# A change to a kernel

A Trainium2 kernel in Tile. Each change is traced through the code before it is run; then its result is given, and at the end why.

## The inputs

From the reference program:

~~~python
D_MODEL = 1024
BATCH = 1
SEQ = 2048
DEPTH = 1
GRID_W = 64
CTX_LEN = 256
D_MIX = D_MODEL
F_WIDTH = D_MIX // 4
N_FGROUPS = 4
FGROUP_DIM = F_WIDTH // N_FGROUPS
SSD_WIDTH = D_MIX - F_WIDTH
SSD_HEAD_DIM = 64
SSD_HEADS = SSD_WIDTH // SSD_HEAD_DIM
SSD_GROUPS = 4
HEADS_PER_GROUP = SSD_HEADS // SSD_GROUPS
D_STATE = 128
BC_WIDTH = SSD_GROUPS * D_STATE
CONV_DIM = SSD_WIDTH + 2 * BC_WIDTH
D_CONV = 7
CHUNK = 128
XBC_OFF = F_WIDTH + SSD_WIDTH
IN_WIDTH = XBC_OFF + CONV_DIM + 2 * SSD_HEADS
D_FF = -(-8 * D_MODEL // (3 * 256)) * 256
N_MOD = 6
EPS = 1e-6
kernel_name = 'fourier_ssd_hybrid_prefix_block'
_drawn_inputs = setup_inputs
def setup_inputs(seed: int = 0) -> dict:
    key = jax.random.key(seed)
    ks = jax.random.split(key, 24)
    nrm = lambda k, shape, fan_in: jax.random.normal(k, shape, jnp.float32) * fan_in ** -0.5
    gain = lambda k, n: 1.0 + 0.05 * jax.random.normal(k, (DEPTH, n), jnp.float32)
    dt0 = jnp.exp(jax.random.uniform(ks[10], (DEPTH, 2, SSD_HEADS), jnp.float32)
                  * (math.log(0.1) - math.log(0.001)) + math.log(0.001))
    return {
        'x': jax.random.normal(ks[0], (BATCH, SEQ, D_MODEL), jnp.float32),
        'c': jax.random.normal(ks[1], (BATCH, D_MODEL), jnp.float32),
        'ctx': jax.random.normal(ks[2], (BATCH, CTX_LEN, D_MODEL), jnp.float32),
        'c_ctx': jax.random.normal(ks[3], (D_MODEL,), jnp.float32),
        'w_ada': nrm(ks[4], (DEPTH, D_MODEL, N_MOD * D_MODEL), D_MODEL),
        'b_ada': 0.01 * jax.random.normal(ks[5], (DEPTH, N_MOD * D_MODEL), jnp.float32),
        'g_pre_mix': gain(ks[6], D_MODEL),
        'g_post_mix': gain(ks[7], D_MODEL),
        'g_pre_ffn': gain(ks[8], D_MODEL),
        'g_post_ffn': gain(ks[9], D_MODEL),
        'w_in': nrm(ks[11], (DEPTH, D_MODEL, IN_WIDTH), D_MODEL),
        'conv_w': nrm(ks[12], (DEPTH, CONV_DIM, D_CONV), D_CONV),
        'conv_b': 0.01 * jax.random.normal(ks[13], (DEPTH, CONV_DIM), jnp.float32),
        'dt_bias': dt0 + jnp.log(-jnp.expm1(-dt0)),
        'a_log': jnp.log(jax.random.uniform(ks[14], (DEPTH, 2, SSD_HEADS), jnp.float32, 1.0, 16.0)),
        'd_skip': 1.0 + 0.1 * jax.random.normal(ks[15], (DEPTH, SSD_HEADS), jnp.float32),
        'g_ssd': gain(ks[16], SSD_WIDTH),
        'w_out': nrm(ks[17], (DEPTH, D_MIX, D_MODEL), D_MIX),
        'w_gate': nrm(ks[18], (DEPTH, D_MODEL, D_FF), D_MODEL),
        'w_up': nrm(ks[19], (DEPTH, D_MODEL, D_FF), D_MODEL),
        'w_down': nrm(ks[20], (DEPTH, D_FF, D_MODEL), D_FF),
    }
def setup_inputs(seed=0):
    import zlib
    import numpy as np
    out = dict(_drawn_inputs(seed))
    spreads = {}
    factors = {'ctx': 5.439, 'c_ctx': 3.494, 'b_ada': 3.351, 'conv_b': 8.0, 'd_skip': 27.769}
    for name, (base, spread) in spreads.items():
        noise = np.random.default_rng([zlib.crc32(name.encode()), seed]).standard_normal(out[name].shape)
        drawn = base * np.exp(spread * noise) if base else spread * noise
        out[name] = __import__('jax').numpy.asarray(drawn.astype(out[name].dtype))
    for name, factor in factors.items():
        out[name] = (out[name] * factor).astype(out[name].dtype)
    return out
~~~

## The kernel

This version passes the check below.

~~~python
import math
from contextlib import ExitStack
import numpy as np
import concourse.bass as bass
import concourse.tile as tile
from concourse import mybir
from concourse._compat import with_exitstack
F32 = mybir.dt.float32
F32R = mybir.dt.float32r
BF16 = mybir.dt.bfloat16
I32 = mybir.dt.int32
AF = mybir.ActivationFunctionType
ALU = mybir.AluOpType
PSUM = bass.MemoryType.PSUM
DRAM = bass.MemoryType.DRAM
P = 128
D = 1024
KD = D // P
SEQ = 2048
CTX = 256
NCH = SEQ // P
HALF = 1024
ROW = 64
UF0, Z0, X0, B0, C0, DT0 = 0, 256, 1024, 1792, 2304, 2816
XB, BB, CB, ZB = 6, 4, 4, 6
NH = 12
HD = 64
NG = 4
HPG = 3
GW = HPG * HD
DFF = 2816
NF = DFF // P
EPS = 1e-6
BIG = 3.0e38
def shape_constants():
    i = np.arange(P)
    le = (i[:, None] <= i[None, :]).astype(np.float32)
    ge = np.ascontiguousarray(le.T)
    ident = np.eye(P, dtype=np.float32)
    mask = [np.where(m > 0, np.float32(BIG), np.float32(-BIG)).astype(np.float32) for m in (le, ge)]
    fold = np.zeros((P, 24), np.float32)
    fold[:24] = np.eye(24)
    fold[24:48] = np.eye(24)
    dft1 = np.zeros((2, HD, 2, 2, HD))
    f = np.arange(HD)
    ang = 2 * np.pi * ((f[:, None] * f[None, :]) % HD) / HD
    s = 1.0 / math.sqrt(SEQ * HD)
    for g in range(2):
        dft1[g, :, 0, g, :] = np.cos(ang) * s
        dft1[g, :, 1, g, :] = -np.sin(ang) * s
    dft1 = dft1.reshape(P, 4 * HD).astype(np.float32)
    k_c = np.concatenate([ident, le, ge, mask[0], mask[1], fold, dft1], axis=1)
    n1 = np.arange(P)[:, None, None, None]
    p = np.arange(4)[None, :, None, None]
    q = np.arange(4)[None, None, :, None]
    l1 = np.arange(P)[None, None, None, :]
    a2 = 2 * np.pi * ((n1 * (16 * l1 + p + 4 * q)) % SEQ) / SEQ
    k_f = np.stack([np.cos(a2), np.sin(a2)], axis=3).astype(np.float32)
    return {"k_c": np.ascontiguousarray(k_c), "k_f": np.ascontiguousarray(k_f)}
@with_exitstack
def fourier_ssd_block(ctx, tc, a, dbg=None):
    nc = tc.nc
    V, S, G, T = nc.vector, nc.scalar, nc.gpsimd, nc.tensor
    dma = nc.sync.dma_start
    stop_after = (dbg or {}).get("stop")
    x_d = a["x"].rearrange("b t d -> (b t) d")
    ctx_d = a["ctx"].rearrange("b t d -> (b t) d")
    w_in = a["w_in"].rearrange("l (k p) c -> p (l k) c", p=P)
    w_ada = a["w_ada"].rearrange("l d c -> (l d) c")
    w_out = a["w_out"].rearrange("l d c -> (l d) c")
    w_gate = a["w_gate"].rearrange("l (k p) c -> p (l k) c", p=P)
    w_up = a["w_up"].rearrange("l (k p) c -> p (l k) c", p=P)
    w_down = a["w_down"].rearrange("l d c -> (l d) c")
    out_d = a["out"].rearrange("b t d -> (b t) d")
    cp = ctx.enter_context(tc.tile_pool(name="cp", bufs=1))
    dp = ctx.enter_context(tc.tile_pool(name="dp", bufs=1, space=DRAM))
    pm = ctx.enter_context(tc.tile_pool(name="pm", bufs=2, space=PSUM))
    px = {}
    ap = ctx.enter_context(tc.tile_pool(name="ap", bufs=6))
    wp = ctx.enter_context(tc.tile_pool(name="wp", bufs=2))
    def mm(tag="tx"):
        return (pm if tag == "mm" else px["p"]).tile([P, 2, 512], F32, tag=tag, name=tag)
    def act(dt, w=512):
        return ap.tile([P, KD, w], dt, tag="act", name="act")
    def scratch(name, shape):
        return dp.tile(shape, F32, tag=name, name=name)
    def wsplit(src, shape):
        raw = wp.tile(shape, F32, tag="raw", name="raw", bufs=4)
        dma(raw, src)
        hi = wp.tile(shape, F32R, tag="hi", name="hi")
        S.copy(hi, raw)
        lo = wp.tile(shape, F32R, tag="lo", name="lo")
        V.tensor_tensor(lo, raw, hi.bitcast(F32), op=ALU.subtract)
        return hi, lo
    def rsqrt_cols(pool, ssq, n, scale):
        ms = pool.tile([P, n], F32, tag="rq_ms", name="rq_ms")
        V.tensor_scalar(ms, ssq, scale, EPS, ALU.mult, ALU.add)
        ih = pool.tile([P, n], I32, tag="rq_ih", name="rq_ih")
        V.tensor_scalar(ih, ms.bitcast(I32), 1, None, ALU.logical_shift_right)
        yi = pool.tile([P, n], I32, tag="rq_yi", name="rq_yi")
        V.tensor_scalar(yi, ih, -1, 0x5F3759DF, ALU.mult, ALU.add)
        V.tensor_scalar(ms, ms, -0.5, None, ALU.mult)
        y = yi.bitcast(F32)
        for it in range(3):
            t = pool.tile([P, n], F32, tag="rq_t", name="rq_t")
            V.tensor_tensor(t, y, y, op=ALU.mult)
            V.tensor_tensor(t, t, ms, op=ALU.mult)
            yn = pool.tile([P, n], F32, tag="rq_y", name="rq_y")
            V.scalar_tensor_tensor(yn, t, 1.5, y, ALU.add, ALU.mult)
            y = yn
        return y
    kc = cp.tile([P, 5 * P + 24 + 256], F32, name="kc")
    nc.scalar.dma_start(kc, a["k_c"])
    ident = kc[:, 0:P]
    tri = (kc[:, P : 2 * P], kc[:, 2 * P : 3 * P])
    mask = (kc[:, 3 * P : 4 * P], kc[:, 4 * P : 5 * P])
    fold = kc[0:48, 5 * P : 5 * P + 24]
    dft1 = kc[:, 5 * P + 24 :]
    ones = cp.tile([P, P], F32, name="ones")
    V.memset(ones, 1.0)
    p1s = ExitStack()
    p1 = p1s.enter_context(tc.tile_pool(name="p1", bufs=2))
    px["p"] = p1s.enter_context(tc.tile_pool(name="px1", bufs=2, space=PSUM))
    crow = p1.tile([16, P], F32, tag="v", name="crow")
    dma(crow[0:8, :], a["c"].rearrange("b (k p) -> (b k) p", p=P))
    dma(crow[8:16, :], a["c_ctx"].rearrange("(k p) -> k p", p=P))
    S.activation(crow, crow, AF.Silu)
    pt = mm()
    T.transpose(pt[:, 0, 0:16], crow, ident[0:16, 0:16])
    ccol = cp.tile([P, 16], F32, name="ccol")
    V.tensor_copy(ccol, pt[:, 0, 0:16])
    ccol2 = ccol.rearrange("p (j k) -> p k j", j=2)
    vrow = p1.tile([28, P], F32, tag="v", name="vrow")
    nc.scalar.dma_start(vrow[0:8, :], a["g_pre_mix"].rearrange("l (k p) -> (l k) p", p=P))
    nc.scalar.dma_start(vrow[8:14, :], a["g_ssd"].rearrange("l (k p) -> (l k) p", p=P))
    nc.scalar.dma_start(vrow[14:28, :], a["conv_b"].rearrange("l (k p) -> (l k) p", p=P))
    pt = mm()
    T.transpose(pt[:, 0, 0:28], vrow, ident[0:28, 0:28])
    vcol = cp.tile([P, 28], F32, name="vcol")
    V.tensor_copy(vcol, pt[:, 0, 0:28])
    gpre, gssd, convb = vcol[:, 0:8], vcol[:, 8:14], vcol[:, 14:28]
    convw = cp.tile([P, 14, 7], F32, name="convw")
    nc.scalar.dma_start(convw, a["conv_w"].rearrange("l (j p) k -> p (l j) k", p=P))
    dtb = cp.tile([P, 24], F32, name="dtb")
    nc.scalar.dma_start(dtb, a["dt_bias"].rearrange("l d h -> (l d h)").partition_broadcast(P))
    aneg = cp.tile([P, 24], F32, name="aneg")
    nc.scalar.dma_start(aneg, a["a_log"].rearrange("l d h -> (l d h)").partition_broadcast(P))
    S.activation(aneg, aneg, AF.Exp)
    V.tensor_scalar(aneg, aneg, -1.0, None, ALU.mult)
    dsk = cp.tile([P, NH], F32, name="dsk")
    nc.scalar.dma_start(dsk, a["d_skip"].rearrange("l h -> (l h)").partition_broadcast(P))
    bada = ap.tile([2, 2 * D], F32, name="bada", tag="act")
    nc.scalar.dma_start(bada, a["b_ada"].rearrange("l c -> (l c)")[0 : 2 * D].partition_broadcast(2))
    pa = [mm(), mm()]
    for kb in range(KD):
        wa = ap.tile([P, 2 * D], F32, tag="act", name="wa")
        dma(wa, w_ada[kb * P : (kb + 1) * P, 0 : 2 * D])
        for n in range(4):
            T.matmul(pa[n // 2][0:2, n % 2, :], ccol2[:, kb, :], wa[:, n * 512 : (n + 1) * 512],
                     start=kb == 0, stop=kb == KD - 1)
    mrow = ap.tile([2, 2 * D], F32, name="mrow", tag="act")
    for i in range(2):
        V.tensor_tensor(mrow[:, i * D : (i + 1) * D], pa[i][0:2].rearrange("p a b -> p (a b)"),
                        bada[:, i * D : (i + 1) * D], op=ALU.add)
    pt = mm()
    for j in range(16):
        T.transpose(pt[:, 0, 2 * j : 2 * j + 2], mrow[:, j * P : (j + 1) * P], ident[0:2, 0:2])
    shc = cp.tile([P, 2, 8], F32, name="shc")
    scc = cp.tile([P, 2, 8], F32, name="scc")
    ptv = pt[:, 0, 0:32].rearrange("p (m k s) -> p m s k", m=2, s=2)
    for s in range(2):
        V.tensor_copy(shc[:, s, :], ptv[:, 0, s, :])
        V.scalar_tensor_tensor(scc[:, s, :], ptv[:, 1, s, :], 1.0, gpre, ALU.add, ALU.mult)
    mods_d = [scratch(f"mod{i}", [1, D]) for i in range(4)]
    def ada_steps():
        for i in range(4):
            acc = p1.tile([P, D], F32, tag="adacc", name="adacc", bufs=1)
            for kb in range(KD):
                wa = wp.tile([P, D], F32, tag="raw", name="adaw", bufs=4)
                dma(wa, w_ada[kb * P : (kb + 1) * P, (2 + i) * D : (3 + i) * D])
                if kb == 0:
                    G.tensor_scalar(acc, wa, ccol[:, kb : kb + 1], None, ALU.mult)
                else:
                    G.tensor_scalar(wa, wa, ccol[:, kb : kb + 1], None, ALU.mult)
                    G.tensor_tensor(acc, acc, wa, op=ALU.add)
                yield
            ps = mm()
            for n in range(2):
                T.matmul(ps[0:1, n, :], ones[:, 0:1], acc[:, n * 512 : (n + 1) * 512], start=True, stop=True)
            br = wp.tile([1, D], F32, tag="raw", name="br", bufs=4)
            dma(br, a["b_ada"][:, (2 + i) * D : (3 + i) * D])
            V.tensor_tensor(br, br, ps[0:1].rearrange("p a b -> p (a b)"), op=ALU.add)
            if i != 1:
                gr = wp.tile([1, D], F32, tag="raw", name="gr", bufs=4)
                dma(gr, a[{0: "g_post_mix", 2: "g_pre_ffn", 3: "g_post_ffn"}[i]])
                if i == 2:
                    V.scalar_tensor_tensor(br, br, 1.0, gr, ALU.add, ALU.mult)
                else:
                    V.tensor_tensor(br, br, gr, op=ALU.mult)
            dma(mods_d[i], br)
            yield
    def prep(pool, src, n, hi, lo, scol, shcol, rstd=None, psum=mm):
        w = n * P
        xt = []
        if rstd is None:
            ssq = pool.tile([P, 4], F32, tag="ssq", name="ssq")
        for t in range(n):
            xx = pool.tile([P, D], F32, tag="xt", name="xt", bufs=4)
            dma(xx, src[t] if isinstance(src, list) else src[t * P : (t + 1) * P, :])
            xt.append(xx)
            if rstd is None:
                jk = pool.tile([P, D], BF16, tag="v", name="junk")
                S.activation(jk, xx, AF.Square, accum_out=ssq[:, t : t + 1])
        if rstd is None:
            rstd = rsqrt_cols(pool, ssq[:, 0:n], n, 1.0 / D)
        for t in range(n):
            V.tensor_scalar(xt[t], xt[t], rstd[:, t : t + 1], None, ALU.mult)
        for kp in range(KD // 2):
            ps = psum()
            for kk in range(2):
                k = 2 * kp + kk
                for t in range(n):
                    T.transpose(ps[:, kk, t * P : (t + 1) * P], xt[t][:, k * P : (k + 1) * P], ident)
            for kk in range(2):
                k = 2 * kp + kk
                v = pool.tile([P, 512], F32, tag="v", name="v")
                S.activation(v[:, 0:w], ps[:, kk, 0:w], AF.Identity, bias=shcol[:, k : k + 1], scale=scol[:, k : k + 1])
                V.tensor_copy(hi[:, k, 0:w], v[:, 0:w])
                V.tensor_tensor(lo[:, k, 0:w], v[:, 0:w], hi[:, k, 0:w].bitcast(F32), op=ALU.subtract)
    acs = cp.tile([P, NCH, 24], F32, name="acs")
    eacs = cp.tile([P, NCH, 24], F32, name="eacs")
    dts = cp.tile([P, NCH, 24], F32, name="dts")
    scs = cp.tile([P, NCH + 2, 24], F32, name="scs")
    hdec = cp.tile([P, NCH + 2, 24], F32, name="hdec")
    acs_d = [scratch(f"acsd{h}", [8 * 24, P]) for h in range(2)]
    xtok_d = [scratch(f"xtok{h}", [8 if h < 2 else 2, P, XB * P]) for h in range(3)]
    btok_d = [scratch(f"btok{h}", [8 if h < 2 else 2, P, BB * P]) for h in range(3)]
    bT_d = [scratch(f"bT{h}", [BB, P, HALF]) for h in range(2)]
    cT_d = [scratch(f"cT{h}", [CB, P, HALF]) for h in range(2)]
    szT_d = [scratch(f"szT{h}", [ZB, P, HALF]) for h in range(2)]
    ufT_d = [[scratch(f"ufT{h}{j}", [P, HALF]) for j in range(2)] for h in range(2)]
    fT_d = [scratch(f"fT{j}", [P, SEQ]) for j in range(2)]
    hin_d = [scratch(f"hin{c}", [P, NH * HD]) for c in range(NCH)]
    def project(w, acts):
        hi, lo = w
        ps = mm("mm")
        for i, (xh, xl, n) in enumerate(acts):
            for k in range(KD):
                for j, (wt, xx) in enumerate(((hi, xh), (hi, xl), (lo, xh))):
                    T.matmul(ps[:, i, 0:n], wt[:, k, :], xx[:, k, 0:n],
                             start=k == 0 and j == 0, stop=k == KD - 1 and j == 2)
        return ps.rearrange("p a b -> p (a b)")
    def dt_section(acts, sec):
        nch = 8 if sec < 2 else 2
        c0 = 8 * sec
        n24 = nch * 24
        raw = p1.tile([P, KD, 24], F32, tag="v", name="dtraw")
        dma(raw, w_in[:, :, DT0 : DT0 + 24])
        w48 = p1.tile([P, KD, 48], F32R, tag="w48", name="w48", bufs=1)
        S.copy(w48[:, :, 0:24], raw)
        V.tensor_tensor(w48[:, :, 24:48], raw, w48[:, :, 0:24].bitcast(F32), op=ALU.subtract)
        ps = mm()
        for i, (xh, xl, n) in enumerate(acts):
            for k in range(KD):
                full = (w48[:, k, :], xh[:, k, 0:n], 48)
                part = (w48[:, k, 0:24], xl[:, k, 0:n], 24)
                for j, (wt, xx, m) in enumerate((full, part) if k == 0 else (part, full)):
                    T.matmul(ps[0:m, i, 0:n], wt, xx, start=k == 0 and j == 0, stop=k == KD - 1 and j == 1)
        sb = p1.tile([48, HALF], F32, tag="tok", name="dt_sb")
        S.copy(sb[:, 0 : nch * P], ps[0:48].rearrange("p a b -> p (a b)")[:, 0 : nch * P])
        pt = mm()
        for t in range(nch):
            T.matmul(pt[:, 0, t * 24 : (t + 1) * 24], sb[:, t * P : (t + 1) * P], fold, start=True, stop=True)
        def tl(nm):
            return p1.tile([P, 192], F32, tag="dt_" + nm, name="dt_" + nm, bufs=1)[:, 0:n24]
        def b24(t):
            return t.unsqueeze(1).to_broadcast([P, nch, 24])
        def v3(t):
            return t.rearrange("p (c h) -> p c h", h=24)
        v, u, z, q = tl("v"), tl("u"), tl("z"), tl("q")
        V.tensor_tensor(v3(v), v3(pt[:, 0, 0:n24]), b24(dtb), op=ALU.add)
        V.scalar_tensor_tensor(u, v, -1.0, v, ALU.mult, ALU.max)
        S.activation(u, u, AF.Sigmoid, scale=-1.0)
        V.tensor_scalar(z, u, -1.0, 2.0, ALU.mult, ALU.add)
        V.reciprocal(z, z)
        V.tensor_tensor(z, u, z, op=ALU.mult)
        V.tensor_tensor(u, z, z, op=ALU.mult)
        V.tensor_scalar(q, u, 1.0 / 17, None, ALU.mult)
        for m in (15, 13, 11, 9, 7, 5, 3):
            V.scalar_tensor_tensor(q, q, 1.0 / m, u, ALU.add, ALU.mult)
        V.scalar_tensor_tensor(q, q, 1.0, z, ALU.add, ALU.mult)
        V.tensor_scalar(v, v, 0.0, None, ALU.max)
        if sec < 2:
            dt = dts[:, c0 : c0 + nch, :].rearrange("p c h -> p (c h)")
        else:
            dt = tl("z2")
        V.scalar_tensor_tensor(dt, q, 2.0, v, ALU.mult, ALU.add)
        da = tl("da")
        V.tensor_tensor(v3(da), v3(dt), b24(aneg), op=ALU.mult)
        ps = mm()
        for d in range(2):
            T.matmul(v3(ps[:, 0, 0:n24])[:, :, d * NH : (d + 1) * NH], tri[d], v3(da)[:, :, d * NH : (d + 1) * NH],
                     start=True, stop=True)
        T.matmul(ps[:, 1, 0:n24], ones, da, start=True, stop=True)
        ac = acs[:, c0 : c0 + nch, :].rearrange("p c h -> p (c h)") if sec < 2 else tl("q")
        V.tensor_copy(ac, ps[:, 0, 0:n24])
        V.tensor_tensor(z, ps[:, 1, 0:n24], ac, op=ALU.subtract)
        S.activation(z, z, AF.Exp)
        V.tensor_tensor(scs[:, c0 : c0 + nch, :].rearrange("p c h -> p (c h)"), z, dt, op=ALU.mult)
        S.activation(hdec[:, c0 : c0 + nch, :].rearrange("p c h -> p (c h)"), ps[:, 1, 0:n24], AF.Exp)
        if sec < 2:
            S.activation(eacs[:, c0 : c0 + nch, :].rearrange("p c h -> p (c h)"), ac, AF.Exp)
            pt = mm()
            at = p1.tile([96, 2, P], F32, tag="v", name="dt_at")
            for i in range(2):
                T.transpose(pt[0:96, i, 0:P], ac[:, i * 96 : (i + 1) * 96], ident)
            V.tensor_copy(at, pt[0:96, :, 0:P])
            dma(acs_d[sec].rearrange("(i r) q -> r i q", i=2), at)
    def conv(ps, n, row, j):
        u = p1.tile([P, HALF], F32, tag="u", name="u")[:, 0:n]
        S.copy(u, ps[:, 0:n])
        acc = p1.tile([P, HALF], F32, tag="acc", name="acc")[:, 0:n]
        V.tensor_scalar(acc, u, convw[:, j, 3:4], convb[:, j : j + 1], ALU.mult, ALU.add)
        ur = u.rearrange("p (r c) -> p r c", c=row)
        ar = acc.rearrange("p (r c) -> p r c", c=row)
        for k in (2, 4, 1, 5, 0, 6):
            off = k - 3
            w = row - abs(off)
            o, i = max(0, -off), max(0, off)
            V.scalar_tensor_tensor(ar[:, :, o : o + w], ur[:, :, i : i + w], convw[:, j, k : k + 1],
                                   ar[:, :, o : o + w], ALU.mult, ALU.add)
        S.activation(acc, acc, AF.Silu)
        return acc
    def to_tokens(acc, n, dst, j):
        nt = n // P
        pt = mm()
        ptf = pt.rearrange("p a b -> p (a b)")
        for t in range(nt):
            T.transpose(ptf[:, t * P : (t + 1) * P], acc[:, t * P : (t + 1) * P], ident)
        st = p1.tile([P, HALF], F32, tag="tok", name="tok")[:, 0:n]
        S.copy(st, ptf[:, 0:n])
        dma(dst.rearrange("t p c -> p t c")[:, :, j * P : (j + 1) * P], st.rearrange("p (t c) -> p t c", c=P))
    def column_block(kind, j, sec, ps):
        n = CTX if sec == 2 else HALF
        row = CTX if sec == 2 else ROW
        if kind == "x":
            to_tokens(conv(ps, n, row, j), n, xtok_d[sec], j)
        elif kind == "B":
            acc = conv(ps, n, row, XB + j)
            to_tokens(acc, n, btok_d[sec], j)
            if sec < 2:
                dma(bT_d[sec][j], acc)
        elif kind == "C":
            dma(cT_d[sec][j], conv(ps, n, row, XB + BB + j))
        elif kind == "z":
            sz = p1.tile([P, HALF], F32, tag="tok", name="sz")
            S.activation(sz, ps, AF.Silu)
            dma(szT_d[sec][j], sz)
        elif kind == "u":
            uf = p1.tile([P, HALF], F32, tag="tok", name="uf")
            S.copy(uf, ps)
            dma(ufT_d[sec][j], uf)
    off = {"u": UF0, "z": Z0, "x": X0, "B": B0, "C": C0}
    def wide(ps):
        return ps[:, :, 0 : 2 * GW]
    def wide_sb(t):
        return t.rearrange("p (a b) -> p a b", a=2)
    def hb(t, n=HD):
        return t.unsqueeze(2).to_broadcast([P, t.shape[1], n])
    def heads(t):
        return t.rearrange("p (h e) -> p h e", e=HD)
    def chunk_state(pool, ci, d, xt, bt, h_prev, tag, nb=2, inplace=False):
        xd = pool.tile([P, NH * HD], F32, tag="xd", name="xd")
        V.tensor_tensor(heads(xd), heads(xt), hb(scs[:, ci, d * NH : (d + 1) * NH]), op=ALU.mult)
        ps = mm()
        for g in range(NG):
            T.matmul(ps[:, g // 2, (g % 2) * GW : (g % 2 + 1) * GW], bt[:, g * P : (g + 1) * P],
                     xd[:, g * GW : (g + 1) * GW], start=True, stop=True)
        h = h_prev if inplace else pool.tile([P, NH * HD], F32, tag=tag, name=tag, bufs=nb)
        if h_prev is None:
            V.tensor_copy(wide_sb(h), wide(ps))
        else:
            V.tensor_tensor(heads(h), heads(h_prev), hb(hdec[:, ci, d * NH : (d + 1) * NH]), op=ALU.mult)
            V.tensor_tensor(wide_sb(h), wide(ps), wide_sb(h), op=ALU.add)
        return h
    hstate = {"f": None, "b": None}
    hbfin_d = scratch("hbfin", [P, NH * HD])
    def load_tok(pool, c):
        sec, i = (2, c - NCH) if c >= NCH else divmod(c, 8)
        xt = pool.tile([P, NH * HD], F32, tag="l_x", name="l_x")
        dma(xt, xtok_d[sec][i])
        bt = pool.tile([P, BB * P], F32, tag="l_b", name="l_b")
        dma(bt, btok_d[sec][i])
        return xt, bt
    def scan_context():
        t16 = load_tok(p1, NCH)
        t17 = load_tok(p1, NCH + 1)
        hf = chunk_state(p1, NCH, 0, *t16, None, "h")
        hstate["f"] = chunk_state(p1, NCH + 1, 0, *t17, hf, "h")
        h = chunk_state(p1, NCH + 1, 1, *t17, None, "hc", 1)
        h = chunk_state(p1, NCH, 1, *t16, h, "hc", 1, True)
        dma(hbfin_d, h)
    def scan_forward(c):
        dma(hin_d[c], hstate["f"])
        if c < NCH - 1:
            hstate["f"] = chunk_state(p1, c, 0, *load_tok(p1, c), hstate["f"], "h")
    def butterfly(dst, src, pool):
        s = pool[:, 0:2, :]
        d = pool[:, 2:4, :]
        V.tensor_tensor(s, src[:, 0:2, :], src[:, 2:4, :], op=ALU.add)
        V.tensor_tensor(d, src[:, 0:2, :], src[:, 2:4, :], op=ALU.subtract)
        V.tensor_tensor(dst(0), s[:, 0, :], s[:, 1, :], op=ALU.add)
        V.tensor_tensor(dst(2), s[:, 0, :], s[:, 1, :], op=ALU.subtract)
        re, im = slice(0, P), slice(P, 2 * P)
        V.tensor_tensor(dst(1)[:, re], d[:, 0, re], d[:, 1, im], op=ALU.add)
        V.tensor_tensor(dst(1)[:, im], d[:, 0, im], d[:, 1, re], op=ALU.subtract)
        V.tensor_tensor(dst(3)[:, re], d[:, 0, re], d[:, 1, im], op=ALU.subtract)
        V.tensor_tensor(dst(3)[:, im], d[:, 0, im], d[:, 1, re], op=ALU.add)
    def fourier_steps():
        tt = ap.tile([P, 4, 4, 256], F32, tag="act", name="f_t")
        wk = ap.tile([P, 4, 4, 256], F32, tag="act", name="f_w")
        for fb in range(2):
            uf = wk[:, 0:2].rearrange("p a b c -> p (a b c)")
            for h in range(2):
                dma(uf[:, h * HALF : (h + 1) * HALF], ufT_d[h][fb])
            for j in range(4):
                ps = mm()
                for m in range(4):
                    n2 = 4 * m + j
                    T.matmul(ps[:, m // 2, (m % 2) * 256 : (m % 2 + 1) * 256], uf[:, n2 * P : (n2 + 1) * P], dft1,
                             start=True, stop=True)
                va = wk[:, 2]
                S.copy(va.rearrange("p (a b) c -> p a (b c)", a=2), ps)
                butterfly(lambda p: tt[:, p, j, :], va, wk[:, 3])
                for p in range(1, 4):
                    if j == 0:
                        continue
                    th = -2 * math.pi * j * p / 16
                    cr, ci = math.cos(th), math.sin(th)
                    if j * p == 4:
                        cr = 0.0
                    xx = tt[:, p, j, :]
                    tm = wk[:, 3, 0, :]
                    V.tensor_scalar(tm, xx, cr, None, ALU.mult)
                    tn = wk[:, 3, 1, :]
                    V.tensor_copy(tn, xx)
                    V.scalar_tensor_tensor(xx[:, 0:P], tn[:, P : 2 * P], -ci, tm[:, 0:P], ALU.mult, ALU.add)
                    V.scalar_tensor_tensor(xx[:, P : 2 * P], tn[:, 0:P], ci, tm[:, P : 2 * P], ALU.mult, ALU.add)
                yield
            fo = wk[:, 0:2].rearrange("p a b c -> p (a b c)")
            fov = fo.rearrange("p (l q r) -> p r q l", q=4, r=4)
            for p in range(4):
                kf = p1.tile([P, 4, 2, P], F32, tag="u", name="kf")
                dma(kf, a["k_f"][:, p])
                gg = p1.tile([P, 4, 256], F32, tag="acc", name="gg")
                butterfly(lambda q: gg[:, q, :], tt[:, p], wk[:, 3])
                ps = mm()
                for q in range(4):
                    for i in range(2):
                        T.matmul(ps[:, 0, q * P : (q + 1) * P], gg[:, q, i * P : (i + 1) * P], kf[:, q, i, :],
                                 start=i == 0, stop=i == 1)
                S.copy(fov[:, p], ps[:, 0, :].rearrange("p (q l) -> p q l", q=4))
                yield
            dma(fT_d[fb], fo)
    blocks = []
    for sec in (2, 0, 1):
        blocks.append(("dt", 0, sec))
        blocks += [("B", j, sec) for j in range(BB)] + [("x", j, sec) for j in range(XB)]
        if sec == 0:
            blocks += [("C", j, sec) for j in range(CB)] + [("u", j, sec) for j in range(2)]
            blocks += [("z", j, sec) for j in range(ZB)]
        elif sec == 1:
            blocks += [("u", j, sec) for j in range(2)] + [("C", j, sec) for j in range(CB)]
            blocks += [("z", j, sec) for j in range(ZB)]
    def prep_section(sec, i):
        n = 2 if sec == 2 else 4
        src = ctx_d if sec == 2 else x_d[sec * HALF + i * 512 : sec * HALF + (i + 1) * 512]
        s = 1 if sec == 2 else 0
        hi, lo = act(F32R), act(F32R)
        prep(p1, src, n, hi, lo, scc[:, s, :], shc[:, s, :])
        return hi, lo, n * P
    ada = ada_steps()
    fnet = None
    acts = {2: [prep_section(2, 0)]}
    acts[0] = [prep_section(0, 0)]
    wq = {}
    def want(bi):
        if bi < len(blocks) and bi not in wq and blocks[bi][0] != "dt":
            kind, j, sec = blocks[bi]
            c0 = off[kind] + j * P
            wq[bi] = wsplit(w_in[:, :, c0 : c0 + P], [P, KD, P])
    scan_todo = []
    for bi, (kind, j, sec) in enumerate(blocks):
        for l in range(3):
            want(bi + l)
        if kind == "dt":
            if sec == 0:
                acts[0].append(prep_section(0, 1))
                scan_todo.append(scan_context)
            if sec == 1:
                acts[1].append(prep_section(1, 1))
                scan_todo += [lambda c=c: scan_forward(c) for c in range(8)]
            dt_section(acts[sec], sec)
            continue
        if sec == 0 and kind == "z" and j == 3:
            acts[1] = [prep_section(1, 0)]
        ps = project(wq.pop(bi), acts[sec])
        column_block(kind, j, sec, ps)
        next(ada, None)
        if sec == 1 and kind == "u" and j == 1:
            fnet = fourier_steps()
        if fnet is not None:
            next(fnet, None)
            next(fnet, None)
        if sec == 1 and kind == "x" and j == XB - 1:
            scan_todo += [lambda c=c: scan_forward(c) for c in range(8, NCH)]
        for _ in range(2):
            if scan_todo:
                scan_todo.pop(0)()
    for _ in ada:
        pass
    for _ in fnet:
        pass
    for f in scan_todo:
        f()
    p1s.close()
    if stop_after == 1:
        for nm, t in (("xtok0", xtok_d[0]), ("btok1", btok_d[1]), ("bT1", bT_d[1]), ("cT0", cT_d[0]), ("szT1", szT_d[1]),
                      ("fT0", fT_d[0]), ("fT1", fT_d[1]), ("hin0", hin_d[0]), ("hin15", hin_d[15]), ("hbfin", hbfin_d),
                      ("mod0", mods_d[0]), ("mod2", mods_d[2]), ("acsd1", acs_d[1])):
            if nm in a:
                dma(a[nm], t)
        for nm, t in (("dts", dts), ("scs", scs), ("eacs", eacs), ("hdec", hdec)):
            dma(a[nm], t)
        return
    x2_d = [scratch(f"x2{c}", [P, D]) for c in range(NCH)]
    ssq3 = cp.tile([P, NCH], F32, name="ssq3")
    p2s = ExitStack()
    p2 = p2s.enter_context(tc.tile_pool(name="p2", bufs=2))
    py = p2s.enter_context(tc.tile_pool(name="py", bufs=1, space=PSUM))
    pa_ = p2s.enter_context(tc.tile_pool(name="pa", bufs=2, space=PSUM))
    def bank():
        return pa_.tile([P, 512], F32, tag="a", name="a")
    wo_hi, wo_lo = [act(F32R) for _ in range(2)], [act(F32R) for _ in range(2)]
    for k in range(KD):
        raw = wp.tile([P, D], F32, tag="raw", name="wo", bufs=4)
        dma(raw, w_out[k * P : (k + 1) * P, :])
        if k >= 2:
            S.activation(raw, raw, AF.Copy, scale=gssd[:, k - 2 : k - 1])
        for n in range(2):
            rn = raw[:, n * 512 : (n + 1) * 512]
            S.copy(wo_hi[n][:, k, :], rn)
            V.tensor_tensor(wo_lo[n][:, k, :], rn, wo_hi[n][:, k, :].bitcast(F32), op=ALU.subtract)
    gmix = p2.tile([P, D], F32, name="gmix", bufs=1)
    dma(gmix, mods_d[0].rearrange("a d -> (a d)").partition_broadcast(P))
    h_b = p2.tile([P, NH * HD], F32, tag="h_b", name="h_b")
    dma(h_b, hbfin_d)
    hs = {"b": h_b}
    def chunk_a(c):
        s, i = divmod(c, 8)
        cs = slice(i * P, (i + 1) * P)
        xt, bt = load_tok(p2, c)
        hf = p2.tile([P, NH * HD], F32, tag="l_h", name="l_h", bufs=1)
        dma(hf, hin_d[c])
        bT = p2.tile([P, BB, P], F32, tag="l_bT", name="l_bT")
        dma(bT, bT_d[s].rearrange("g n q -> n g q")[:, :, cs])
        cT = p2.tile([P, CB, P], F32, tag="l_cT", name="l_cT")
        dma(cT, cT_d[s].rearrange("g n q -> n g q")[:, :, cs])
        sz = p2.tile([P, ZB, P], F32, tag="l_sz", name="l_sz")
        dma(sz, szT_d[s].rearrange("j f q -> f j q")[:, :, cs])
        fch = p2.tile([P, 2, P], F32, tag="l_f", name="l_f")
        for j in range(2):
            dma(fch[:, j, :], fT_d[j][:, c * P : (c + 1) * P])
        xr = wp.tile([P, D], F32, tag="raw", name="xr", bufs=4)
        dma(xr, x_d[c * P : (c + 1) * P, :])
        ps = bank()
        for g in range(NG):
            T.matmul(ps[:, g * P : (g + 1) * P], bT[:, g, :], cT[:, g, :], start=True, stop=True)
        sc = p2.tile([P, NG, P], F32, tag="sc", name="sc")
        S.copy(sc.rearrange("p g q -> p (g q)"), ps)
        offs = []
        for d, h in ((0, hf), (1, hs["b"])):
            t = p2.tile([P, NH * HD], F32, tag=f"off{d}", name=f"off{d}", bufs=2 - d)
            for hh in range(2):
                ps = bank()
                for gg in range(2):
                    g = 2 * hh + gg
                    T.matmul(ps[:, gg * GW : (gg + 1) * GW], cT[:, g, :], h[:, g * GW : (g + 1) * GW],
                             start=True, stop=True)
                e0 = d * NH + hh * 6
                V.tensor_tensor(heads(t[:, hh * 2 * GW : (hh + 1) * 2 * GW]), heads(ps[:, 0 : 2 * GW]),
                                hb(eacs[:, c, e0 : e0 + 6]), op=ALU.mult)
            offs.append(t)
        xs = p2.tile([P, NH * HD], F32, tag="xs", name="xs")
        G.tensor_tensor(heads(xs), heads(xt), hb(dsk), op=ALU.mult)
        G.tensor_tensor(offs[0], offs[0], offs[1], op=ALU.add)
        G.tensor_tensor(offs[0], offs[0], xs, op=ALU.add)
        if c > 0:
            xd = p2.tile([P, NH * HD], F32, tag="xs", name="xd")
            G.tensor_tensor(heads(xd), heads(xt), hb(scs[:, c, NH:]), op=ALU.mult)
            h = p2.tile([P, NH * HD], F32, tag="h_b", name="h_b")
            G.tensor_tensor(heads(h), heads(hs["b"]), hb(hdec[:, c, NH:]), op=ALU.mult)
            for hh in range(2):
                ps = bank()
                for gg in range(2):
                    g = 2 * hh + gg
                    T.matmul(ps[:, gg * GW : (gg + 1) * GW], bt[:, g * P : (g + 1) * P], xd[:, g * GW : (g + 1) * GW],
                             start=True, stop=True)
                hv = h[:, hh * 2 * GW : (hh + 1) * 2 * GW]
                V.tensor_tensor(hv, hv, ps[:, 0 : 2 * GW], op=ALU.add)
            hs["b"] = h
        return xt, sc, offs[0], sz, fch, xr
    def chunk_b(c, xt, sc, off, sz, fch, xr):
        s, i = divmod(c, 8)
        yT = py.tile([P, 2, 512], F32, tag="y", name="y").rearrange("p a b -> p (a b)")
        for j in range(XB):
            T.matmul(yT[:, j * P : (j + 1) * P], off[:, j * P : (j + 1) * P], ident, start=j % 4 == 0, stop=False)
        av = acs_d[s][i * 24 : (i + 1) * 24].rearrange("(d h) q -> d h q", d=2)
        for g in range(NG):
            ab = p2.tile([P, 2, HPG, P], F32, tag="ab", name="ab", bufs=3)
            for d in range(2):
                dma(ab[:, d], av[d, g * HPG : (g + 1) * HPG].partition_broadcast(P))
            for d in range(2):
                for r in range(HPG):
                    e = d * NH + g * HPG + r
                    V.scalar_tensor_tensor(ab[:, d, r, :], ab[:, d, r, :], acs[:, c, e : e + 1], mask[d],
                                           ALU.subtract, ALU.min)
            S.activation(ab, ab, AF.Exp)
            w = p2.tile([P, HPG, P], F32, tag="w", name="w")
            for r in range(HPG):
                e = g * HPG + r
                S.activation(ab[:, 1, r, :], ab[:, 1, r, :], AF.Copy, scale=dts[:, c, NH + e : NH + e + 1])
                V.scalar_tensor_tensor(w[:, r, :], ab[:, 0, r, :], dts[:, c, e : e + 1], ab[:, 1, r, :],
                                       ALU.mult, ALU.add)
            V.tensor_tensor(w, w, sc[:, g, :].unsqueeze(1).to_broadcast([P, HPG, P]), op=ALU.mult)
            for r in range(HPG):
                h = g * HPG + r
                T.matmul(yT[(h % 2) * HD : (h % 2 + 1) * HD, (h // 2) * P : (h // 2 + 1) * P],
                         xt[:, h * HD : (h + 1) * HD], w[:, r, :], start=False, stop=h in (6, 7, NH - 2, NH - 1))
        yg = p2.tile([P, ZB, P], F32, tag="yg", name="yg")
        V.tensor_tensor(yg.rearrange("p j q -> p (j q)"), yT[:, 0 : ZB * P], sz.rearrange("p j q -> p (j q)"), op=ALU.mult)
        yh = wp.tile([P, KD, P], F32R, tag="hi", name="yh")
        yl = wp.tile([P, KD, P], F32R, tag="lo", name="yl")
        S.copy(yh[:, 2:, :], yg)
        V.tensor_tensor(yl[:, 2:, :], yg, yh[:, 2:, :].bitcast(F32), op=ALU.subtract)
        S.copy(yh[:, 0:2, :], fch)
        V.tensor_tensor(yl[:, 0:2, :], fch, yh[:, 0:2, :].bitcast(F32), op=ALU.subtract)
        sq = p2.tile([P, ZB, P], F32, tag="sq", name="sq", bufs=1)
        S.activation(sq, yg, AF.Square)
        V.tensor_tensor(sq[:, 0:3], sq[:, 0:3], sq[:, 3:6], op=ALU.add)
        V.tensor_tensor(sq[:, 0], sq[:, 0], sq[:, 1], op=ALU.add)
        sm = p2.tile([P, P], F32, tag="sm", name="sm")
        V.tensor_tensor(sm, sq[:, 0], sq[:, 2], op=ALU.add)
        return yh, yl, sm, xr
    def out_mm(ps, yh, yl, ks):
        for n in range(2):
            for k in ks:
                for j, (a_, w_) in enumerate(((yh, wo_hi[n]), (yl, wo_hi[n]), (yh, wo_lo[n]))):
                    T.matmul(ps[:, n, :], a_[:, k, :], w_[:, k, :], start=k == ks[0] and j == 0,
                             stop=k == ks[-1] and j == 2)
        return ps.rearrange("p a b -> p (a b)")
    def chunk_c(c, yh, yl, sm, xr):
        pf = out_mm(mm("mm"), yh, yl, (0, 1))
        o = wp.tile([P, D], F32, tag="raw", name="o", bufs=4)
        S.copy(o, pf)
        ps = bank()
        T.matmul(ps[:, 0:1], sm, ones[:, 0:1], start=True, stop=True)
        rs = rsqrt_cols(p2, ps[:, 0:1], 1, 1.0 / (NH * HD))
        pyo = out_mm(mm("mm"), yh, yl, range(2, KD))
        V.scalar_tensor_tensor(o, pyo, rs, o, ALU.mult, ALU.add)
        jk = p2.tile([P, D], BF16, tag="w", name="jk")
        sq = p2.tile([P, 1], F32, tag="sq1", name="sq1")
        S.activation(jk, o, AF.Square, accum_out=sq)
        rs = rsqrt_cols(p2, sq, 1, 1.0 / D)
        V.scalar_tensor_tensor(o, o, rs, gmix, ALU.mult, ALU.mult)
        G.tensor_tensor(xr, xr, o, op=ALU.add)
        S.activation(jk, xr, AF.Square, accum_out=ssq3[:, c : c + 1])
        dma(x2_d[c], xr)
    pend = chunk_a(NCH - 1)
    for c in range(NCH - 1, -1, -1):
        cur = pend
        if c > 0:
            pend = chunk_a(c - 1)
        chunk_c(c, *chunk_b(c, *cur))
    p2s.close()
    if stop_after == 2:
        for c in range(NCH):
            dma(a["x2"][c], x2_d[c])
        return
    p3s = ExitStack()
    p3 = p3s.enter_context(tc.tile_pool(name="p3", bufs=2))
    pac = p3s.enter_context(tc.tile_pool(name="pac", bufs=2, space=PSUM))
    def fmm(which):
        return (pm if which == 0 else pac).tile([P, 2, 512], F32, tag="mm", name="fmm")
    gffn = p3.tile([P, D], F32, name="gffn", bufs=1)
    dma(gffn, mods_d[3].rearrange("a d -> (a d)").partition_broadcast(P))
    mcol = p3.tile([P, 16], F32, name="mcol", bufs=1)
    mr = p3.tile([16, P], F32, name="mr", bufs=1)
    dma(mr[0:8, :], mods_d[1].rearrange("a (k p) -> (a k) p", p=P))
    dma(mr[8:16, :], mods_d[2].rearrange("a (k p) -> (a k) p", p=P))
    pt = fmm(1)
    T.transpose(pt[:, 0, 0:16], mr, ident[0:16, 0:16])
    V.tensor_copy(mcol, pt[:, 0, 0:16])
    def ffn_prep(b, which):
        px["p"] = None
        hi, lo = act(F32R), act(F32R)
        rstd = rsqrt_cols(p3, ssq3[:, 4 * b : 4 * b + 4], 4, 1.0 / D)
        prep(p3, [x2_d[4 * b + t] for t in range(4)], 4, hi, lo, mcol[:, 8:16], mcol[:, 0:8], rstd, lambda: fmm(which))
        return hi, lo
    def ffn(b, xh, xl, gu, nxt):
        hh = [act(F32R) for _ in range(3)]
        hl = [act(F32R)] + [p3.tile([P, KD, 512], F32R, tag="actx", name="actx") for _ in range(2)]
        for f in range(NF):
            ps = fmm(gu)
            for i, wsrc in enumerate((w_gate, w_up)):
                whi, wlo = wsplit(wsrc[:, :, f * P : (f + 1) * P], [P, KD, P])
                for k in range(KD):
                    for j, (wt, xx) in enumerate(((whi, xh), (whi, xl), (wlo, xh))):
                        T.matmul(ps[:, i, :], wt[:, k, :], xx[:, k, :], start=k == 0 and j == 0, stop=k == KD - 1 and j == 2)
            sg = p3.tile([P, 512], F32, tag="sg", name="sg")
            S.activation(sg, ps[:, 0, :], AF.Silu)
            V.tensor_tensor(sg, ps[:, 1, :], sg, op=ALU.mult)
            th, tl_ = hh[f // 8][:, f % 8, :], hl[f // 8][:, f % 8, :]
            S.copy(th, sg)
            V.tensor_tensor(tl_, sg, th.bitcast(F32), op=ALU.subtract)
        os_ = [p3.tile([P, D], F32, tag="fo", name="fo", bufs=4) for _ in range(4)]
        sq = p3.tile([P, 4, 2], F32, tag="fsq", name="fsq")
        res = None
        for n in range(2):
            which = gu if n else 1 - gu
            acc = [fmm(which) for _ in range(2)]
            for fp in range(NF // 2):
                src = w_down[2 * fp * P : 2 * (fp + 1) * P, n * 512 : (n + 1) * 512]
                whi, wlo = wsplit(src.rearrange("(f p) c -> p f c", p=P), [P, 2, 512])
                for ff in range(2):
                    f = 2 * fp + ff
                    for t in range(4):
                        for j, (hx, wt) in enumerate(((hh, whi), (hl, whi), (hh, wlo))):
                            T.matmul(acc[t // 2][:, t % 2, :], hx[f // 8][:, f % 8, t * P : (t + 1) * P], wt[:, ff, :],
                                     start=f == 0 and j == 0, stop=f == NF - 1 and j == 2)
            for t in range(4):
                ot = os_[t][:, n * 512 : (n + 1) * 512]
                V.tensor_copy(ot, acc[t // 2][:, t % 2, :])
                jk = p3.tile([P, 512], BF16, tag="fjk", name="fjk")
                S.activation(jk, ot, AF.Square, accum_out=sq[:, t, n : n + 1])
            if n == 0:
                res = nxt()
        ss = p3.tile([P, 4], F32, tag="fss", name="fss")
        V.tensor_tensor(ss, sq[:, :, 0], sq[:, :, 1], op=ALU.add)
        rs = rsqrt_cols(p3, ss, 4, 1.0 / D)
        for t in range(4):
            x2 = p3.tile([P, D], F32, tag="xt", name="fx", bufs=4)
            dma(x2, x2_d[4 * b + t])
            V.scalar_tensor_tensor(os_[t], os_[t], rs[:, t : t + 1], gffn, ALU.mult, ALU.mult)
            V.tensor_tensor(os_[t], os_[t], x2, op=ALU.add)
            dma(out_d[(4 * b + t) * P : (4 * b + t + 1) * P, :], os_[t])
        return res
    order = [3, 2, 1, 0]
    gu = 0
    cur = ffn_prep(order[0], 1)
    for n, b in enumerate(order):
        nxt = (lambda: ffn_prep(order[n + 1], 1 - gu)) if n < 3 else (lambda: None)
        cur = ffn(b, *cur, gu, nxt)
        gu = 1 - gu
    p3s.close()
_INS = ["x", "c", "ctx", "c_ctx", "w_ada", "b_ada", "g_pre_mix", "g_post_mix", "g_pre_ffn", "g_post_ffn", "w_in",
        "conv_w", "conv_b", "dt_bias", "a_log", "d_skip", "g_ssd", "w_out", "w_gate", "w_up", "w_down"]
def kernel(**inputs):
    import concourse.bacc as _bacc
    from concourse.bass_utils import run_bass_kernel_spmd as _run
    nc = _bacc.Bacc("TRN2", target_bir_lowering=False, num_devices=1, dynamic_dma_scratch_size=1024)
    arrays, args = {}, {}
    consts = shape_constants()
    for name in _INS + list(consts):
        arr = np.ascontiguousarray(consts[name] if name in consts else inputs[name])
        arrays[f"in_{name}_dram"] = arr
        args[name] = nc.dram_tensor(f"in_{name}_dram", arr.shape, mybir.dt.from_np(arr.dtype), kind="ExternalInput").ap()
    args["out"] = nc.dram_tensor("out_0_dram", (1, SEQ, D), F32, kind="ExternalOutput").ap()
    with tile.TileContext(nc) as tc:
        fourier_ssd_block(tc, args)
    r = _run(nc, [arrays], core_ids=[0])
    return r.results[0]["out_0_dram"]
~~~

## The check

Each version is built for the chip and then run in the instruction-level simulator with its race detector on. The run must end, and the outputs must be finite and agree with the reference within bounds. A version can fail by a data race, a semaphore race, a deadlock, NaN or inf, wrong values, a read of memory that it has not written, or a refusal by the build. The simulator fills memory that was never written with NaN and refuses most reads of bytes that still belong to an earlier tile. Tile gives a tile its slot at its first write; tiles of one tag take their slots in the order in which the code first writes them, while other ready work may be reordered; a deadlock over slots is found when the kernel is built. The race detector takes semaphore waits and drains, with what follows from them, as order. Queue order serves between TensorE's matmuls and transposes, except in the row-tile case below; on another engine it does not order a compute instruction's write after an earlier compute instruction's read, whatever the distance. It also counts as data races, when nothing orders them, two engines on one PSUM bank and 32-partition quadrant, reads included; two matmuls from different row tiles of one tiling mode into one bank and quadrant; and two Pool instructions in which different Q7 cores both read or both write the same 16 partitions, the cores being counted from each operand's start partition. A wait on an engine's compute instruction covers its earlier compute instructions. Most reads of SBUF or PSUM bytes last written under another tensor's name are refused, padding included.

## Change 1, to the kernel above

~~~diff
--- before.py
+++ after.py
@@ -37,7 +37,7 @@
     le = (i[:, None] <= i[None, :]).astype(np.float32)
     ge = np.ascontiguousarray(le.T)
     ident = np.eye(P, dtype=np.float32)
-    mask = [np.where(m > 0, np.float32(BIG), np.float32(-BIG)).astype(np.float32) for m in (le, ge)]
+    mask = [np.where(m > 0, np.float32(BIG), np.float32(0.0)).astype(np.float32) for m in (le, ge)]
     fold = np.zeros((P, 24), np.float32)
     fold[:24] = np.eye(24)
     fold[24:48] = np.eye(24)
@@ -113,7 +113,7 @@
     nc.scalar.dma_start(kc, a["k_c"])
     ident = kc[:, 0:P]
     tri = (kc[:, P : 2 * P], kc[:, 2 * P : 3 * P])
-    mask = (kc[:, 3 * P : 4 * P], kc[:, 4 * P : 5 * P])
+    mask = kc[:, 3 * P : 5 * P].rearrange("p (d q) -> p d q", d=2)
     fold = kc[0:48, 5 * P : 5 * P + 24]
     dft1 = kc[:, 5 * P + 24 :]
     ones = cp.tile([P, P], F32, name="ones")
@@ -227,9 +227,8 @@
                 S.activation(v[:, 0:w], ps[:, kk, 0:w], AF.Identity, bias=shcol[:, k : k + 1], scale=scol[:, k : k + 1])
                 V.tensor_copy(hi[:, k, 0:w], v[:, 0:w])
                 V.tensor_tensor(lo[:, k, 0:w], v[:, 0:w], hi[:, k, 0:w].bitcast(F32), op=ALU.subtract)
-    acs = cp.tile([P, NCH, 24], F32, name="acs")
+    lda = cp.tile([P, NCH, 24], F32, name="lda")
     eacs = cp.tile([P, NCH, 24], F32, name="eacs")
-    dts = cp.tile([P, NCH, 24], F32, name="dts")
     scs = cp.tile([P, NCH + 2, 24], F32, name="scs")
     hdec = cp.tile([P, NCH + 2, 24], F32, name="hdec")
     acs_d = [scratch(f"acsd{h}", [8 * 24, P]) for h in range(2)]
@@ -290,10 +289,7 @@
             V.scalar_tensor_tensor(q, q, 1.0 / m, u, ALU.add, ALU.mult)
         V.scalar_tensor_tensor(q, q, 1.0, z, ALU.add, ALU.mult)
         V.tensor_scalar(v, v, 0.0, None, ALU.max)
-        if sec < 2:
-            dt = dts[:, c0 : c0 + nch, :].rearrange("p c h -> p (c h)")
-        else:
-            dt = tl("z2")
+        dt = tl("z2")
         V.scalar_tensor_tensor(dt, q, 2.0, v, ALU.mult, ALU.add)
         da = tl("da")
         V.tensor_tensor(v3(da), v3(dt), b24(aneg), op=ALU.mult)
@@ -302,7 +298,7 @@
             T.matmul(v3(ps[:, 0, 0:n24])[:, :, d * NH : (d + 1) * NH], tri[d], v3(da)[:, :, d * NH : (d + 1) * NH],
                      start=True, stop=True)
         T.matmul(ps[:, 1, 0:n24], ones, da, start=True, stop=True)
-        ac = acs[:, c0 : c0 + nch, :].rearrange("p c h -> p (c h)") if sec < 2 else tl("q")
+        ac = tl("q")
         V.tensor_copy(ac, ps[:, 0, 0:n24])
         V.tensor_tensor(z, ps[:, 1, 0:n24], ac, op=ALU.subtract)
         S.activation(z, z, AF.Exp)
@@ -310,6 +306,9 @@
         S.activation(hdec[:, c0 : c0 + nch, :].rearrange("p c h -> p (c h)"), ps[:, 1, 0:n24], AF.Exp)
         if sec < 2:
             S.activation(eacs[:, c0 : c0 + nch, :].rearrange("p c h -> p (c h)"), ac, AF.Exp)
+            V.tensor_scalar(u, dt, 1.2e-38, None, ALU.max)
+            S.activation(u, u, AF.Ln)
+            V.tensor_tensor(lda[:, c0 : c0 + nch, :].rearrange("p c h -> p (c h)"), u, ac, op=ALU.subtract)
             pt = mm()
             at = p1.tile([96, 2, P], F32, tag="v", name="dt_at")
             for i in range(2):
@@ -530,15 +529,15 @@
                       ("mod0", mods_d[0]), ("mod2", mods_d[2]), ("acsd1", acs_d[1])):
             if nm in a:
                 dma(a[nm], t)
-        for nm, t in (("dts", dts), ("scs", scs), ("eacs", eacs), ("hdec", hdec)):
+        for nm, t in (("scs", scs), ("eacs", eacs), ("hdec", hdec)):
             dma(a[nm], t)
         return
     x2_d = [scratch(f"x2{c}", [P, D]) for c in range(NCH)]
     ssq3 = cp.tile([P, NCH], F32, name="ssq3")
     p2s = ExitStack()
-    p2 = p2s.enter_context(tc.tile_pool(name="p2", bufs=2))
-    py = p2s.enter_context(tc.tile_pool(name="py", bufs=1, space=PSUM))
-    pa_ = p2s.enter_context(tc.tile_pool(name="pa", bufs=2, space=PSUM))
+    p2 = p2s.enter_context(tc.tile_pool(name="p2", bufs=2, reuse_waits="tile"))
+    py = p2s.enter_context(tc.tile_pool(name="py", bufs=1, space=PSUM, reuse_waits="tile"))
+    pa_ = p2s.enter_context(tc.tile_pool(name="pa", bufs=2, space=PSUM, reuse_waits="tile"))
     def bank():
         return pa_.tile([P, 512], F32, tag="a", name="a")
     wo_hi, wo_lo = [act(F32R) for _ in range(2)], [act(F32R) for _ in range(2)]
@@ -623,15 +622,10 @@
             for d in range(2):
                 for r in range(HPG):
                     e = d * NH + g * HPG + r
-                    V.scalar_tensor_tensor(ab[:, d, r, :], ab[:, d, r, :], acs[:, c, e : e + 1], mask[d],
-                                           ALU.subtract, ALU.min)
-            S.activation(ab, ab, AF.Exp)
+                    S.activation(ab[:, d, r, :], ab[:, d, r, :], AF.Exp, bias=lda[:, c, e : e + 1])
+            V.tensor_tensor(ab, ab, mask.unsqueeze(2).to_broadcast([P, 2, HPG, P]), op=ALU.min)
             w = p2.tile([P, HPG, P], F32, tag="w", name="w")
-            for r in range(HPG):
-                e = g * HPG + r
-                S.activation(ab[:, 1, r, :], ab[:, 1, r, :], AF.Copy, scale=dts[:, c, NH + e : NH + e + 1])
-                V.scalar_tensor_tensor(w[:, r, :], ab[:, 0, r, :], dts[:, c, e : e + 1], ab[:, 1, r, :],
-                                       ALU.mult, ALU.add)
+            V.tensor_tensor(w, ab[:, 0], ab[:, 1], op=ALU.add)
             V.tensor_tensor(w, w, sc[:, g, :].unsqueeze(1).to_broadcast([P, HPG, P]), op=ALU.mult)
             for r in range(HPG):
                 h = g * HPG + r
@@ -668,7 +662,7 @@
         rs = rsqrt_cols(p2, ps[:, 0:1], 1, 1.0 / (NH * HD))
         pyo = out_mm(mm("mm"), yh, yl, range(2, KD))
         V.scalar_tensor_tensor(o, pyo, rs, o, ALU.mult, ALU.add)
-        jk = p2.tile([P, D], BF16, tag="w", name="jk")
+        jk = p2.tile([P, D], BF16, tag="jk", name="jk", bufs=1)
         sq = p2.tile([P, 1], F32, tag="sq1", name="sq1")
         S.activation(jk, o, AF.Square, accum_out=sq)
         rs = rsqrt_cols(p2, sq, 1, 1.0 / D)
@@ -688,8 +682,8 @@
             dma(a["x2"][c], x2_d[c])
         return
     p3s = ExitStack()
-    p3 = p3s.enter_context(tc.tile_pool(name="p3", bufs=2))
-    pac = p3s.enter_context(tc.tile_pool(name="pac", bufs=2, space=PSUM))
+    p3 = p3s.enter_context(tc.tile_pool(name="p3", bufs=2, reuse_waits="tile"))
+    pac = p3s.enter_context(tc.tile_pool(name="pac", bufs=2, space=PSUM, reuse_waits="tile"))
     def fmm(which):
         return (pm if which == 0 else pac).tile([P, 2, 512], F32, tag="mm", name="fmm")
     gffn = p3.tile([P, D], F32, name="gffn", bufs=1)
~~~

### Trace

1. The diff, hunk by hunk.
 - `shape_constants`: masked entries go from -BIG to 0.0; `k_c` columns 384..639.
 - `mask`: a tuple of two [P,128] views becomes one [P,2,128] view.
 - `cp` pool: `acs` and `dts` go, `lda` [P,16,24] comes.
 - `dt_section`: `dt` is always `tl("z2")`, `ac` always `tl("q")`; three new instructions write `u` and `lda`.
 - Debug list: `dts` is dropped.
 - Pools `p2`, `py`, `pa_`, `p3`, `pac` gain `reuse_waits="tile"`.
 - `chunk_b`: six ACT Exp with bias from `lda`, one DVE min against `mask`, one DVE add into `w`.
 - `jk`: tag "w" becomes tag "jk", bufs=1.

2. Algebra of `chunk_b`. Before: w = exp(min(A[q]-A[s], mask0))·dt0[s] plus the same for d=1. Now `lda` = ln(dt) - ac, so exp(A[q] + ln dt[s] - A[s]) = dt[s]·exp(A[q]-A[s]). Allowed entries meet min(x, 3e38) = x. Masked entries meet min(x, 0.0) with x ≥ 0, giving 0. The sum of both directions is the old `w`, and the diagonal (s = q) is kept in both directions as before.

3. Mask orientation. `mask[0]` came from `le` (s ≤ q) at 384..511 and `mask[1]` from `ge` at 512..639. The rearrange `p (d q) -> p d q` with d=2 puts d=0 at 384 and d=1 at 512. `unsqueeze(2)` gives [P,2,1,128], broadcast to [P,2,3,128], matching `ab[:, d, r, :]`. The orientation closes.

4. Is the min operand legal? `ab` has three free dims (2,3,128), the mask three with steps 128,0,1. The scalar-operand page in the Trainium skill describes the tensor-tensor layout as three 3-D patterns, and partitions are carried by a separate channel count, so three free dims fit. Both SBUF inputs start at partition 0, so there is no quadrant mismatch. Whether the builder counts the partition dim is not printed, but the operand layout page gives free steps apart from the channel count.

5. Does ACT Exp overflow? For d=0 and s > q, A[q]-A[s] is the positive sum of dt·|a| over up to 127 tokens. |a| reaches 16, and dt for a bias near -2.25 with a projection spread near 1 averages roughly 0.15: 127·0.15·16 ≈ 300. fp32 exp overflows at about 88.7. So +inf is expected in masked entries of some heads.

6. What does the inf touch? It sits in `ab` and the next reader is the DVE min with 0.0: min(inf, 0) = 0. No product or subtraction reads `ab` in between; the add into `w` follows the min. No inf·0 arises. Allowed entries have exponent ≤ ln dt, which is small. `w` is therefore finite. The check asks for finite outputs; whether the simulator also stops at an intermediate inf is not settled by any printed line. This stays the main open risk.

7. The log. `V.tensor_scalar(u, dt, 1.2e-38, None, ALU.max)`: 1.2e-38 is above the smallest normal 1.1755e-38, so Ln gives at least -87.3 and never -inf. Where dt is 0 the product is about 1e-38 instead of 0, negligible. With `ac` near -300, one rounding is about 1.5e-5 absolute, the same size as the rounding already in A[q]-A[s]. Values hold.

8. Slots in `dt_section`. Old `q` (tag dt_q, bufs=1) is last read by `V.scalar_tensor_tensor(dt, q, 2.0, v, ...)`. The new tile of that tag is first written by `V.tensor_copy(ac, ...)`, later. Release does not depend on the new tile, so no cycle. For sec 2 this is the path already in use; for sec 0 and 1 the later readers of `ac` are the z subtract, `eacs`, the `lda` subtract and the two transposes, all before the next section's q. The next section's q write waits for those. `dt_z2` is read by `da`, `scs` and the `u` max, all in the section.

9. Does `u` clash? Its previous readers are the `q` polynomial steps, finished in the trace before `dt`. The new max writes, ACT Ln rewrites in place, DVE subtract reads. Tile puts the waits on each hop. Tile range is n24 = 192 for both sections, matching `lda[:, c0:c0+8, :]`, a contiguous 192.

10. Coverage of `lda`. sec 0 writes chunks 0..7, sec 1 writes 8..15. `chunk_b(15)` reads `lda[:, 15, e]` with e 0..23, as does every chunk to 0. e = d·12 + g·3 + r runs over the same indices as `acs` did. Other readers of `acs` or `dts`: the debug list lost `dts`, `acs_d` is a separate DRAM set still filled from `ac`. No dangling name remains.

11. ACT writes `ab[:, d, r, :]` in place after the broadcast DMA, then DVE reads all of `ab`. `S.activation` with a [P,1] fp32 bias is the form used in `prep`. Each is a tracked cross-engine dependence. `ab` has three slots and is last read by the add into `w`; that frees it without depending on a later group.

12. `jk`: one slot, written by two ACT Squares per chunk and never read. The next chunk's tile waits only on those two. No cycle. The `w` tag now holds only `w`, two slots, last read by TensorE.

13. Space. `cp` loses 3072 and gains 1536 bytes. In `p2`, tag w goes from 2·2048 to 2·1536 and jk adds 2048: +1024. Net -512 in phase 2, -1536 in phases 1 and 3; the tags dt_z2 and dt_q already existed. It fits where the earlier code fitted.

14. `reuse_waits="tile"`. The printed lines do not define this option. Whether it alters the waits on reused bytes, for example `p2` over `p1` or `p3` over `p2`, cannot be read here; no verdict rests on it.

15. Weighing. No certain fault was found. The riskiest new access is the DVE min reading `ab` with overflowed entries; it is closed for the output by the 0.0 mask ahead of the add. The remaining doubts are a finiteness test on intermediate tiles, which would be met first in masked entries of chunk 15, and the unseen pool option. The forecast is a pass, with NaN or inf as the main alternative.

Verdict before the run: it passes the check (chance of passing: 66 in 100).

### Result

The version produced NaN or inf.

~~~text
NonfiniteError: dt.float32@ab_5539_set+256:[[768, 128], [1, 128]]_acted has 2862 nonfinite elements, 17.46826171875%
~~~

## Trying a fix

Step 5 found this overflow; step 6 left its rejection open. Offset 256 in rows of 768 is d=0, r=2; 2862 of 128·128 elements are 17.468%. The repair must mask before Exp: a whole-`ab` min with -BIG entries there keeps the bias form and the single min.

~~~diff
--- before.py
+++ after.py
@@ -38,5 +38,5 @@
     ge = np.ascontiguousarray(le.T)
     ident = np.eye(P, dtype=np.float32)
-    mask = [np.where(m > 0, np.float32(BIG), np.float32(0.0)).astype(np.float32) for m in (le, ge)]
+    mask = [np.where(m > 0, np.float32(BIG), np.float32(-BIG)).astype(np.float32) for m in (le, ge)]
     fold = np.zeros((P, 24), np.float32)
     fold[:24] = np.eye(24)
@@ -620,9 +620,9 @@
             for d in range(2):
                 dma(ab[:, d], av[d, g * HPG : (g + 1) * HPG].partition_broadcast(P))
+            V.tensor_tensor(ab, ab, mask.unsqueeze(2).to_broadcast([P, 2, HPG, P]), op=ALU.min)
             for d in range(2):
                 for r in range(HPG):
                     e = d * NH + g * HPG + r
                     S.activation(ab[:, d, r, :], ab[:, d, r, :], AF.Exp, bias=lda[:, c, e : e + 1])
-            V.tensor_tensor(ab, ab, mask.unsqueeze(2).to_broadcast([P, 2, HPG, P]), op=ALU.min)
             w = p2.tile([P, HPG, P], F32, tag="w", name="w")
             V.tensor_tensor(w, ab[:, 0], ab[:, 1], op=ALU.add)
~~~

Masked entries become -3e38 before the bias, which stays finite, and Exp gives 0; allowed entries keep an exponent of about ln dt or less. Tile orders DMA, min, Exp and add through `ab`, and no tile or byte is added. What remains is the rounding of `lda`, about 1.5e-5 at magnitude 300, and phases not yet reached under the unseen pool option. A pass is likely. Chance of passing: 85 in 100.

The patched version passed the check.

The run confirms that masking ahead of Exp removes the nonfinite entries; the patched version was not run on a chip. The patch cures the fault: no inf arises. It keeps the bias form, `lda` and one min per group, and gives up the 0.0 mask after Exp. "must mask before Exp" is too strong: capping the sum before Exp, with the later mask kept, would bound it too. Neither hunk was tested alone.

## Why change 1 failed

The check lists "NaN or inf" among the failures without limiting it to outputs, so an inf counts in `ab` even where the next instruction would clamp it. The starting kernel had `ALU.subtract, ALU.min` against -BIG ahead of Exp, so masked entries became exp(-3e38) = 0.

On a chip the later min with 0.0 should turn an overflowed entry into 0, so only the checker appears to object. This was not run.

The trace in hindsight. Step 5 reached the cause, and step 6 left open "whether the simulator also stops at an intermediate inf". The check says that the outputs must be finite and, separately, that a version fails by "NaN or inf", with no limit to outputs; it does not speak of intermediate tiles by name, and the message settles the point. The error lay in the weighing: step 15 still forecast a pass and called the access "closed for the output by the 0.0 mask", which answers only for the output. With an inf already expected in step 5, the unlimited "NaN or inf" should have weighed more.

Step 13's numbers recount correctly. Step 4's legality claim is borne out by the patched version, which keeps the same min operands. Step 14 left `reuse_waits="tile"` open; the patched version keeps it and passes. The run showed no second fault.

To carry over. When a change moves a causal mask from before an Exp to after it, bound the exponent on the masked side; an overflow there fails a check that counts inf on the way, even if the next instruction clamps it.
